# A change to a kernel

A Trainium2 kernel in Tile for eight cores. Each change is traced through the code before it is run; then its result is given, and at the end why.

## The inputs

From the reference program:

~~~python
D_MODEL = 1024
BATCH = 1
SEQ = 1024
DEPTH = 1
HEAD_DIM = 64
W_FOX = (D_MODEL * 3 // 8) // HEAD_DIM * HEAD_DIM
N_HEADS_FOX = W_FOX // HEAD_DIM
CONV_CH = D_MODEL // 4
W_DIL = D_MODEL - W_FOX - CONV_CH
N_HEADS_DIL = W_DIL // HEAD_DIM
DILATION_PAIRS = ((128, 1), (512, 4), (2048, 16))
CONV_K = 31
FFN_CONV_K = 3
D_FF = ((8 * D_MODEL // 3 + 127) // 128) * 128
Q_BLOCK = 128
EPS = 1e-6
OFF_QA = 0
OFF_KA = OFF_QA + W_FOX
OFF_VA = OFF_KA + W_FOX
OFF_FA = OFF_VA + W_FOX
OFF_QB = OFF_FA + N_HEADS_FOX
OFF_KB = OFF_QB + W_DIL
OFF_VB = OFF_KB + W_DIL
OFF_GV = OFF_VB + W_DIL
OFF_GG = OFF_GV + CONV_CH
N_IN = OFF_GG + CONV_CH
kernel_name = 'hybrid_fox_dilated_conformer_convffn'
_first_inputs = setup_float32
_narrow_inputs = setup_float32
~~~

The reference program's inputs, by name, type and shape, before any split over the cores:

~~~text
x: bfloat16 [1, 1024, 1024]
ln1_g: bfloat16 [1, 1024]
w_in: bfloat16 [1, 1024, 2822]
b_forget: bfloat16 [1, 6]
g_out_fox: bfloat16 [1, 384]
g_out_dil: bfloat16 [1, 384]
conv_w: bfloat16 [1, 31, 256]
conv_b: bfloat16 [1, 256]
cnorm_g: bfloat16 [1, 256]
cnorm_b: bfloat16 [1, 256]
w_o: bfloat16 [1, 1024, 1024]
ln2_g: bfloat16 [1, 1024]
w_up: bfloat16 [1, 1024, 5632]
ffn_conv_w: bfloat16 [1, 3, 5632]
ffn_conv_b: bfloat16 [1, 5632]
w_down: bfloat16 [1, 2816, 1024]
g_final: bfloat16 [1024]
~~~

## The kernel

This version passes the check below.

~~~python
from contextlib import ExitStack
import numpy as np
import ml_dtypes
import concourse.bass as bass
from concourse import mybir
from concourse.libnrt import PhysicalAddress
from concourse.replica_groups import get_dma_mask_from_physical, logical_to_physical_core_id
bf = mybir.dt.bfloat16
f32 = mybir.dt.float32
f16 = mybir.dt.float16
A = mybir.AluOpType
F = mybir.ActivationFunctionType
EPS = 1e-6
NEG = -60000.0
NF = 22
def input_shard_spec():
    return {}
def _count(delta):
    c = ((delta >= 0) & (delta <= 128)).astype(np.int64)
    c += (delta >= 0) & (delta <= 512) & (delta % 4 == 0)
    c += (delta >= 0) & (delta <= 2048) & (delta % 16 == 0)
    return c
SLOTS = [[0, 3, 4, 7], [1, 2, 5, 6]]
def _tables():
    p = np.arange(128)
    bft = ml_dtypes.bfloat16
    ma = np.zeros((2, 128, 1024), np.float32)
    mb = np.zeros((4, 128, 2560), np.float32)
    def mask(dil, delta):
        c = _count(delta) if dil else (delta >= 0).astype(np.int64)
        return np.where(c > 0, np.log(np.maximum(c, 1)), NEG)
    for dil in range(2):
        ma[dil] = mask(dil, p[:, None] - (np.arange(1024)[None] - 896))
        for par in range(2):
            o = 0
            for j in range(4):
                n = 256 * (j + 1)
                q = SLOTS[par][j] * 128 + p
                mb[dil * 2 + par][:, o:o + n] = mask(dil, q[:, None] - np.arange(n)[None])
                o += n
    eye = np.eye(128, dtype=np.float32)
    ids = np.zeros((2, 128, 256), np.float32)
    ids[0, :, 0:128] = eye
    ids[1, :, 128:256] = eye
    flags = np.zeros((8, 128, 8), np.float32)
    for r in range(8):
        flags[r, :, 0] = 1 - r % 2
        flags[r, :, 1] = r % 2
        flags[r, :, 2] = 1.0 if r < 4 else 0.0
        flags[r, :, 3] = 0.0 if r == 0 else 1.0
        flags[r, :, 4] = EPS
        flags[r, :, 5] = -0.5
        flags[r, :, 6] = 1.0
    hsel = np.zeros((16, 52), np.float32)
    for r in range(8):
        for t in range(2):
            for r2 in range(8):
                hsel[2 * r + t, 2 * r2 + t] = r // 4 == r2 // 4
    for i in range(2):
        for t in range(2):
            for c, r in ((0, 0), (1, 1), (2, 3)):
                hsel[2 * (4 * i + r) + t, 16 + 2 * (3 * i + c) + t] = 1
            for c, rs in ((0, (0, 1)), (2, (2, 3))):
                for r in rs:
                    hsel[2 * (4 * i + r) + t, 28 + 2 * (3 * i + c) + t] = 1
            hsel[2 * (4 * i + 2) + t, 40 + 2 * (3 * i + 1) + t] = 1
    return dict(
        hsel=hsel.astype(bft),
        ma=ma.astype(np.float16), mb=mb.astype(np.float16), ids=ids.astype(bft), flags=flags,
        eye=eye.astype(bft),
        tri=np.triu(np.ones((128, 128), np.float32)).astype(bft),
        gone=np.ones((128, 128), np.float32),
    )
def kernel(tc, ins, outs):
    nc = tc.nc
    x = ins["x"][0]
    w_in = ins["w_in"][0]
    T = _tables()
    D = {k: nc.inline_tensor(v, name="tb_" + k) for k, v in T.items()}
    pid = nc.sync.partition_id()
    snap = nc.sync.snap
    dil = snap(pid // 4)
    par = snap(pid % 2)
    r4 = snap(pid % 4)
    ha = snap(r4 + (r4 + 2) // 3)
    hb = snap((r4 // 2) * 4 + 1)
    GR = [list(range(8))]
    SYNC = mybir.DependencyInfo(mybir.DependencyClass.Sync, mybir.DependencyReason.DATA)
    def tie(a, b):
        tc.add_manual_dep(a.ins, b.ins.name, SYNC)
    persist = tc.sbuf_pool(name="persist", bufs=1, side="left")
    with persist as pp, tc.sbuf_pool(name="big", bufs=1, side="right", reuse_waits="tile") as pb:
        wo = pp.tile([128, 8, 1024], bf, name="wo")
        wup = pp.tile([128, 8, 5632], bf, name="wup")
        eye = pp.tile([128, 128], bf, name="eye")
        ones = pp.tile([128, 128], bf, name="ones")
        flg = pp.tile([128, 8], f32, name="flg")
        gone = pp.tile([128, 128], f32, name="gone")
        dum2 = pp.tile([128, 1], f32, name="dum2")
        mhalf = pp.tile([128, 1], f32, name="mhalf")
        vec1 = pp.tile([128, 90], f32, name="vec1")
        vech = pp.tile([128, 4], f32, name="vech")
        vec2 = pp.tile([128, 176], f32, name="vec2")
        xw = pp.tile([128, 8, 160], bf, name="xw")
        yT = pp.tile([128, 8, 130], bf, name="yT")
        xp = pp.tile([128, 8, 130], f32, name="xp")
        src = pp.tile([128, 9, 128], bf, name="src")
        yt = pp.tile([128, 8, 128], bf, name="yt")
        yh = pp.tile([16, 128], bf, name="yh")
        hsel = pp.tile([16, 52], bf, name="hsel")
        hg = pp.tile([16, 16], f32, name="hg")
        s0, s1, nfox, hfl = (flg[:, i:i + 1] for i in range(4))
        one1 = pp.tile([128, 1], f32, name="one1")
        onec = one1[:, 0:1]
        CW, G1, G2, GO, CB, NG, NB = 0, 62, 70, 78, 84, 86, 88
        def rstd(out, sums, n, np_=128):
            nc.vector.tensor_scalar(out=out, in0=sums, scalar1=1.0 / n, scalar2=EPS, op0=A.mult, op1=A.add)
            w = out.shape[-1]
            nc.gpsimd.tensor_tensor(out=out, in0=out, in1=mhalf[0:np_, :].to_broadcast([np_, w]), op=A.pow)
        def col_sums(col, chunks, parts):
            for i, (c0, w) in enumerate(parts):
                for k, c in enumerate(chunks):
                    nc.tensor.matmul(col[0:w, i:i + 1], lhsT=c[:, c0:c0 + w], rhs=ones[:, 0:1], start=(k == 0), stop=(k == len(chunks) - 1))
        def col_rstd(pool, col, parts, n, tag):
            rs = [pool.tile([w, 1], f32, name=f"{tag}r{i}") for i, (c0, w) in enumerate(parts)]
            for i, (c0, w) in enumerate(parts):
                rstd(rs[i][:], col[0:w, i:i + 1], n, w)
            return rs
        def diags(pool, rs, parts, name, **kw):
            ds = [pool.tile([w, w], f32, name=f"{name}d{i}", **kw) for i, (c0, w) in enumerate(parts)]
            for i, (c0, w) in enumerate(parts):
                nc.vector.tensor_scalar(out=ds[i][:], in0=eye[0:w, 0:w], scalar1=rs[i][:, 0:1], scalar2=None, op0=A.mult)
            return ds
        def spread(out, ds, parts):
            for i, (c0, w) in enumerate(parts):
                nc.tensor.matmul(out[:, c0:c0 + w], lhsT=gone[0:w, :], rhs=ds[i][:], start=True, stop=True)
        def rstd_rows(pool, out, col, chunks, parts, n, tag):
            col_sums(col, chunks, parts)
            spread(out, diags(pool, col_rstd(pool, col, parts, n, tag), parts, tag), parts)
        right = ExitStack()
        with (
            tc.sbuf_pool(name="ph1", bufs=1, side="left") as p1,
            tc.psum_pool(name="ps1", bufs=1) as ps,
        ):
            st1 = p1.tile([90, 128], bf, name="st1")
            st2 = p1.tile([88, 2, 128], bf, name="st2")
            wc = p1.tile([128, 8, 512], bf, name="wc")
            ma = p1.tile([128, 1024], f16, name="ma")
            mb = p1.tile([128, 2560], f16, name="mb")
            ids = p1.tile([128, 256], bf, name="ids")
            tri = p1.tile([128, 128], bf, name="tri")
            bfor = p1.tile([128, 2], bf, name="bfor")
            qk = p1.tile([128, 8, 256], bf, name="qk")
            dgp = tc.sbuf_pool(name="dgp", bufs=1, side="right")
            dg = right.enter_context(dgp).tile([128, 62, 128], bf, name="dg")
            pjs = ExitStack()
            pj_pool = pjs.enter_context(tc.sbuf_pool(name="proj", bufs=1, side="right"))
            wall = pj_pool.tile([128, 8, 386], bf, name="wall")
            xT = pb.tile([128, 8, 8, 128], bf, name="xT", tag="big")
            dma = nc.sync.dma_start
            act_dma = nc.scalar.dma_start
            def xload(t):
                nc.sync.dma_start_transpose(out=xT[:, t, :, :], in_=x[t * 128:(t + 1) * 128, :])
            act_dma(out=st1[G1:G1 + 8, :], in_=ins["ln1_g"][0].rearrange("(k p) -> k p", p=128))
            act_dma(out=eye[:], in_=D["eye"][:, :])
            w3 = w_in.rearrange("(k p) c -> p k c", p=128)
            xload(0)
            with nc.allow_non_contiguous_dma(reason="forget gate columns"):
                for j in range(3):
                    for hi, h in enumerate((ha, hb)):
                        off = snap(dil * 1158 + h * 64 + j * 384)
                        dma(out=wall[:, :, j * 128 + hi * 64:j * 128 + hi * 64 + 64], in_=w3[:, :, bass.ds(off, 64)])
                for hi, h in enumerate((ha, hb)):
                    dma(out=wall[:, :, 384 + hi:385 + hi], in_=w3[:, :, bass.ds(snap(h + 1152), 1)])
                for t in range(1, 4):
                    xload(t)
                for hi, h in enumerate((ha, hb)):
                    dma(out=bfor[:, hi:hi + 1], in_=ins["b_forget"][:, bass.ds(h, 1)].to_broadcast([128, 1]))
            act_dma(out=st1[CW:CW + 62, :], in_=ins["conv_w"][0].rearrange("k (c p) -> (k c) p", p=128))
            act_dma(out=st1[G2:G2 + 8, :], in_=ins["ln2_g"][0].rearrange("(k p) -> k p", p=128))
            act_dma(out=st1[GO:GO + 3, :], in_=ins["g_out_fox"][0].rearrange("(k p) -> k p", p=128))
            act_dma(out=st1[GO + 3:GO + 6, :], in_=ins["g_out_dil"][0].rearrange("(k p) -> k p", p=128))
            act_dma(out=st1[CB:CB + 2, :], in_=ins["conv_b"][0].rearrange("(k p) -> k p", p=128))
            act_dma(out=st1[NG:NG + 2, :], in_=ins["cnorm_g"][0].rearrange("(k p) -> k p", p=128))
            act_dma(out=st1[NB:NB + 2, :], in_=ins["cnorm_b"][0].rearrange("(k p) -> k p", p=128))
            dma(out=flg[:], in_=D["flags"][bass.ds(pid, 1), :, :].rearrange("o p f -> (o p) f"))
            wcl = lambda k: dma(out=wc[:, k:k + 2, :], in_=w3[:, k:k + 2, 2310:2822])
            xload(4)
            nc.sync.dma_start_transpose(out=xw[:, :, 32:160], in_=x[bass.ds(snap(pid * 128), 128), :])
            hal = snap((pid * 128 + 7 * 32 * 4 + 96) % 1024)
            nc.sync.dma_start_transpose(out=xw[:, :, 0:32], in_=x[bass.ds(hal, 32), :])
            xload(5)
            xload(6)
            xload(7)
            dma(out=tri[:], in_=D["tri"][:, :])
            dma(out=gone[:], in_=D["gone"][:, :])
            dma(out=ids[:], in_=D["ids"][bass.ds(par, 1), :, :].rearrange("o p f -> (o p) f"))
            for k in range(0, 8, 2):
                wcl(k)
            loads = []
            def load(out, in_):
                d = dma(out=out, in_=in_)
                loads.append(d)
                if len(loads) > 3:
                    tie(d, loads[-4])
            dma(out=ma[:], in_=D["ma"][bass.ds(dil, 1), :, :].rearrange("o p f -> (o p) f"))
            i4 = snap(dil * 2 + par)
            dma(out=mb[:], in_=D["mb"][bass.ds(i4, 1), :, :].rearrange("o p f -> (o p) f"))
            dma(out=hsel[:], in_=D["hsel"][:, :])
            act_dma(out=st2[0:88, 0, :], in_=ins["ffn_conv_w"][0, 0:2].rearrange("k (c p) -> (k c) p", p=128))
            act_dma(out=st2[0:44, 1, :], in_=ins["ffn_conv_w"][0, 2].rearrange("(c p) -> c p", p=128))
            act_dma(out=st2[44:88, 1, :], in_=ins["ffn_conv_b"][0].rearrange("(c p) -> c p", p=128))
            for k in range(8):
                load(wo[:, k, :], ins["w_o"][0, k * 128:(k + 1) * 128, :])
            wu3 = ins["w_up"][0].rearrange("(k p) c -> p k c", p=128)
            def load_up(f):
                for gv in range(2):
                    for k in (0, 4):
                        c = gv * 2816 + f * 128
                        load(wup[:, k:k + 4, c:c + 256], wu3[:, k:k + 4, c:c + 256])
            def load_down(out, f):
                load(out, ins["w_down"][0, f * 128:(f + 2) * 128, :].rearrange("(j p) c -> p j c", p=128))
            for f in range(0, 4, 2):
                load_up(f)
            nc.vector.memset(ones[:], 1.0)
            nc.vector.memset(mhalf[:], -0.5)
            nc.vector.memset(one1[:], 1.0)
            nc.scalar.activation(out=dum2[:], in_=onec, func=F.Softplus)
            wz = qk[:, 0:2, :]
            nc.vector.memset(wz, 0.0)
            tp = ps.tile([128, 512], bf, name="tp_v", tag="mm")
            nc.tensor.transpose(tp[:, 0:90], st1[:], eye[0:90, 0:90])
            nc.vector.tensor_copy(out=vec1[:], in_=tp[:, 0:90])
            nc.vector.tensor_scalar(out=vech[:], in0=vec1[:, NG:NG + 4], scalar1=0.5, scalar2=None, op0=A.mult)
            warm = ps.tile([128, 512], f32, name="warm", tag="yo")
            for i in range(10):
                nc.tensor.matmul(warm[:], lhsT=qk[:, 0, 0:128], rhs=wz, start=True, stop=True)
            for k in range(8):
                g = vec1[:, G1 + k:G1 + k + 1]
                if k % 2 == 0:
                    nc.vector.tensor_scalar(out=wall[:, k, :], in0=wall[:, k, :], scalar1=g, scalar2=None, op0=A.mult)
                else:
                    nc.scalar.activation(out=wall[:, k, :], in_=wall[:, k, :], func=F.Copy, scale=g)
            Q = [p1.tile([128, 1024], bf, name="Qa"), p1.tile([128, 512], bf, name="Qb")]
            K = [p1.tile([128, 1024], bf, name="Ka"), p1.tile([128, 1024], bf, name="Kb")]
            V = p1.tile([128, 8, 2, 65], bf, name="V")
            for h in range(2):
                nc.gpsimd.memset(Q[h][64:128, :], 1.0)
                nc.gpsimd.memset(K[h][64:128, :], 0.0)
                nc.gpsimd.memset(V[:, :, h, 64:65], 1.0)
            nc.gpsimd.memset(src[:, 0, :], 0.0)
            z = p1.tile([128, 8, 2], f32, name="z")
            lf = p1.tile([128, 8, 2], f32, name="lf")
            rst = p1.tile([128, 8], f32, name="rst")
            ch = p1.tile([128, 8, 35], bf, name="ch")
            cr = p1.tile([128, 8, 2], f32, name="cr")
            nm = p1.tile([128, 12], f32, name="nm")
            nc.gpsimd.memset(ch[:], 0.0)
            ssq = ps.tile([128, 12], f32, name="ssq", tag="mm")
            def squares(t):
                sq = pj_pool.tile([128, 8, 128], bf, name="sq", tag="sq", bufs=2)
                nc.vector.tensor_tensor(out=sq[:], in0=xT[:, t], in1=xT[:, t], op=A.mult)
                for k in range(8):
                    nc.tensor.matmul(ssq[:, t:t + 1], lhsT=sq[:, k, :], rhs=ones[:, 0:1], start=(k == 0), stop=(k == 7))
                rstd(rst[:, t:t + 1], ssq[:, t:t + 1], 1024)
            def gates(t):
                o = ssq[:, 2 * t - 4:2 * t - 2]
                for k in range(8):
                    nc.tensor.matmul(o, lhsT=xT[:, t, k, :], rhs=wall[:, k, 384:386], start=(k == 0), stop=(k == 7))
                logit(t, o)
            def logit(t, o):
                nc.vector.scalar_tensor_tensor(out=z[:, t, :], in0=o, scalar=rst[:, t:t + 1], in1=bfor[:], op0=A.mult, op1=A.add)
            def project(t):
                n = 386 if t < 6 else 384
                pj = ps.tile([128, 1024], f32, name="pj", tag="st", bufs=2)
                for k in range(8):
                    nc.tensor.matmul(pj[:, 0:n], lhsT=xT[:, t, k, :], rhs=wall[:, k, 0:n], start=(k == 0), stop=(k == 7))
                r = rst[:, t:t + 1]
                nc.vector.tensor_scalar(out=qk[:, t, :], in0=pj[:, 0:256], scalar1=r, scalar2=None, op0=A.mult)
                if t < 6:
                    logit(t, pj[:, 384:386])
                nc.scalar.activation(out=V[:, t, :, 0:64], in_=pj[:, 256:384].rearrange("p (h d) -> p h d", h=2), func=F.Copy, scale=r)
            def diag(j, eng):
                w = vec1[:, CW + j:CW + j + 1]
                if eng == "act":
                    nc.scalar.activation(out=dg[:, j, :], in_=eye[:], func=F.Copy, scale=w)
                elif eng == "dve":
                    nc.vector.tensor_scalar(out=dg[:, j, :], in0=eye[:], scalar1=w, scalar2=None, op0=A.mult)
                else:
                    nc.gpsimd.tensor_scalar(out=dg[:, j, :], in0=eye[:], scalar1=w, scalar2=1.0, op0=A.mult, op1=A.mult)
            def forget():
                nc.scalar.activation(out=lf[:], in_=z[:], func=F.Softplus, scale=-1.0)
                nc.scalar.activation(out=dum2[:], in_=onec, func=F.Exp)
                lfh = p1.tile([128, 2, 8, 2], bf, name="lfh")
                nc.vector.tensor_copy(out=lfh[:, 0], in_=lf[:])
                nc.vector.tensor_tensor(out=lfh[:, 1], in0=lf[:], in1=lfh[:, 0], op=A.subtract)
                cs = ps.tile([128, 8, 2], f32, name="cs", tag="mm")
                for i in range(2):
                    nc.tensor.matmul(cs[:], lhsT=tri[:], rhs=lfh[:, i], start=(i == 0), stop=False)
                for s in range(1, 8):
                    for i in range(2):
                        nc.tensor.matmul(cs[:, s:8, :], lhsT=ones[:], rhs=lfh[:, i, 0:8 - s, :], start=False, stop=(s == 7 and i == 1))
                hi, mid, lw = (ch[:, :, i:i + 33:32] for i in range(3))
                nc.vector.tensor_scalar(out=hi, in0=cs[:], scalar1=nfox, scalar2=None, op0=A.mult)
                nc.vector.scalar_tensor_tensor(out=cr[:], in0=cs[:], scalar=nfox, in1=hi, op0=A.mult, op1=A.subtract)
                nc.vector.tensor_copy(out=mid, in_=cr[:])
                nc.vector.tensor_tensor(out=lw, in0=cr[:], in1=mid, op=A.subtract)
                for g in range(2):
                    row = ps.tile([35, 512], f32, name="row", tag="pt", bufs=2)
                    for t in range(4):
                        nc.tensor.matmul(row[:, t * 128:(t + 1) * 128], lhsT=ch[:, 4 * g + t, :], rhs=eye[:], start=True, stop=True)
                    for h in range(2):
                        o, i_ = K[h][64:67, g * 512:(g + 1) * 512], row[32 * h:32 * h + 3, :]
                        if g == 0:
                            nc.vector.tensor_copy(out=o, in_=i_)
                        else:
                            nc.scalar.copy(out=o, in_=i_)
            def heads(g):
                a, b = 4 * g, 4 * g + 4
                c0, c1 = a * 128, b * 128
                kt = ps.tile([128, 512], bf, name="kt", tag="pt", bufs=2)
                for t in range(a, b):
                    nc.tensor.transpose(kt[:, (t - a) * 128:(t - a + 1) * 128], qk[:, t, 128:256], eye[:])
                nc.vector.tensor_copy(out=K[0][0:64, c0:c1], in_=kt[0:64, :])
                nc.vector.tensor_copy(out=K[1][0:64, c0:c1], in_=kt[64:128, :])
                qt = ps.tile([64, 512], bf, name="qt", tag="pt", bufs=2)
                for t in range(a, b):
                    nc.tensor.transpose(qt[:, (t - a) * 128:(t - a + 1) * 128], qk[:, t, 0:64], eye[:])
                nc.scalar.activation(out=Q[0][0:64, c0:c1], in_=qt[:], func=F.Copy, scale=0.125)
            def shared_q(g):
                qs = ps.tile([64, 256], f32, name="qs", tag="pt", bufs=2)
                for j in range(2 * g, 2 * g + 2):
                    o = qs[:, (j - 2 * g) * 128:(j - 2 * g + 1) * 128]
                    nc.tensor.matmul(o, lhsT=qk[:, SLOTS[0][j], 64:128], rhs=ids[:, 0:128], start=True, stop=False)
                    nc.tensor.matmul(o, lhsT=qk[:, SLOTS[1][j], 64:128], rhs=ids[:, 128:256], start=False, stop=True)
                nc.scalar.activation(out=Q[1][0:64, 256 * g:256 * g + 256], in_=qs[:], func=F.Copy, scale=0.125)
            offs = [0, 256, 768, 1536]
            units = [(0, 0), (0, 1), (1, 0), (0, 2), (1, 1), (0, 3), (0, 7), (1, 3), (0, 6), (1, 2), (0, 5), (0, 4)]
            yos = {}
            class Unit:
                def __init__(self, i):
                    self.i = i
                    self.h, self.j = units[i]
                    self.n = (self.j + 1) * (128 if self.h == 0 else 256)
                def scores(self):
                    h, j, n = self.h, self.j, self.n
                    self.s = ps.tile([128, 1024], f32, name="s", tag="st", bufs=2)
                    for c in range(0, n, 512):
                        e = min(n, c + 512)
                        nc.tensor.matmul(self.s[:, c:e], lhsT=Q[h][:, j * 128:(j + 1) * 128], rhs=K[h][:, c:e], start=True, stop=True)
                def soft(self):
                    h, j, n = self.h, self.j, self.n
                    mask = ma[:, 896 - j * 128:1024] if h == 0 else mb[:, offs[j]:offs[j] + n]
                    m = nm[:, h * 8 + j:h * 8 + j + 1]
                    sm = p1.tile([128, 1024], f32, name="sm", tag="sm", bufs=2)
                    nc.vector.tensor_tensor_reduce(out=sm[:, 0:n], in0=self.s[:, 0:n], in1=mask, scale=-1.0, scalar=3e38,
                                                   op0=A.add, op1=A.min, accum_out=m)
                    self.P = p1.tile([128, 1024], bf, name="P", tag="P", bufs=2)
                    nc.scalar.activation(out=self.P[:, 0:n], in_=sm[:, 0:n], func=F.Exp, scale=-1.0, bias=m)
                def turn(self):
                    n = self.n
                    pt = ps.tile([128, 1024], bf, name="pt", tag="pt", bufs=2)
                    for kb in range(n // 128):
                        nc.tensor.transpose(pt[:, kb * 128:(kb + 1) * 128], self.P[:, kb * 128:(kb + 1) * 128], eye[:])
                    self.PT = p1.tile([128, 1024], bf, name="PT", tag="PT", bufs=2)
                    if self.i % 2:
                        nc.scalar.copy(out=self.PT[:, 0:n], in_=pt[:, 0:n])
                    else:
                        nc.vector.tensor_copy(out=self.PT[:, 0:n], in_=pt[:, 0:n])
                def values(self):
                    h, j, n = self.h, self.j, self.n
                    g = self.i // 6
                    if g not in yos:
                        yos[g] = ps.tile([128, 6, 65], f32, name="yo", tag="yo")
                    u = j - 4 * g if h == 0 else 4 + j - 2 * g
                    for kb in range(n // 128):
                        nc.tensor.matmul(yos[g][:, u, :], lhsT=self.PT[:, kb * 128:(kb + 1) * 128], rhs=V[:, kb, h, :], start=(kb == 0), stop=(kb == n // 128 - 1))
            def finish(g):
                yo = yos[g]
                rc = p1.tile([128, 10], f32, name="rc", tag="rc", bufs=2)
                nc.vector.reciprocal(out=rc[:, 0:6], in_=yo[:, :, 64])
                nc.vector.tensor_scalar(out=rc[:, 6:8], in0=rc[:, 4:6], scalar1=s0, scalar2=None, op0=A.mult)
                nc.vector.tensor_scalar(out=rc[:, 8:10], in0=rc[:, 4:6], scalar1=s1, scalar2=None, op0=A.mult)
                b0 = 1 + 4 * g
                nc.vector.tensor_tensor(out=src[:, b0:b0 + 4, 0:64], in0=yo[:, 0:4, 0:64],
                                        in1=rc[:, 0:4].unsqueeze(2).to_broadcast([128, 4, 64]), op=A.mult)
                nc.vector.tensor_tensor(out=src[:, b0:b0 + 4:3, 64:128], in0=yo[:, 4:6, 0:64],
                                        in1=rc[:, 6:8].unsqueeze(2).to_broadcast([128, 2, 64]), op=A.mult)
                nc.vector.tensor_tensor(out=src[:, b0 + 1:b0 + 3, 64:128], in0=yo[:, 4:6, 0:64],
                                        in1=rc[:, 8:10].unsqueeze(2).to_broadcast([128, 2, 64]), op=A.mult)
            ms = ExitStack()
            ms.enter_context(tc.manual_schedule(engines={mybir.EngineType.Pool}))
            dj = list(range(62))
            CVP = [(32, 128), (0, 32)]
            cv = {}
            squares(0)
            for t in range(8):
                if t < 5:
                    squares(t + 1)
                project(t)
                if t == 4:
                    squares(6)
                    squares(7)
                    gates(6)
                    gates(7)
                for eng in ("pool", "act", "pool", "act", "pool", "act", "pool", "pool" if t < 4 else "dve"):
                    if dj:
                        diag(dj.pop(0), eng)
                if t == 4:
                    nc.vector.tensor_scalar(out=xw[:, :, 0:32], in0=xw[:, :, 0:32], scalar1=hfl, scalar2=None, op0=A.mult)
                    sqw = p1.tile([128, 8, 160], bf, name="sqw", tag="sm", bufs=2)
                    nc.scalar.activation(out=sqw[:], in_=xw[:], func=F.Square)
                if t == 5:
                    forget()
                    sw = ps.tile([128, 164], f32, name="sw", tag="yo")
                    col_sums(sw[:, 160:162], [sqw[:, k, :] for k in range(8)], CVP)
                    cv["r"] = col_rstd(p1, sw[:, 160:162], CVP, 1024, "sw")
                if t == 6:
                    xg = p1.tile([128, 8, 160], bf, name="xg", tag="sm", bufs=2)
                    for k in range(8):
                        nc.vector.tensor_scalar(out=xg[:, k, :], in0=xw[:, k, :], scalar1=vec1[:, G1 + k:G1 + k + 1], scalar2=None, op0=A.mult)
                    rw = p1.tile([128, 160], f32, name="rw", tag="PT", bufs=2)
                    spread(sw, diags(p1, cv["r"], CVP, "sw", tag="P", bufs=2), CVP)
                    nc.vector.tensor_copy(out=rw[:], in_=sw[:, 0:160])
                if t == 3:
                    heads(0)
                    shared_q(0)
            pjs.close()
            wda = pb.tile([128, 8, 1024], bf, name="wda", tag="big")
            for f in range(4, NF, 2):
                load_up(f)
                if f <= 10:
                    load_down(wda[:, f - 4:f - 2, :], f - 4)
            q1 = right.enter_context(tc.sbuf_pool(name="ph1b", bufs=1, side="right", reuse_waits="tile"))
            cin = q1.tile([128, 2, 160], bf, name="cin")
            gvs = q1.tile([128, 2, 160], f32, name="gvs")
            ggs = q1.tile([128, 2, 160], f32, name="ggs")
            rwb = rw[:].unsqueeze(1).to_broadcast([128, 2, 160])
            yc = q1.tile([128, 2, 130], bf, name="yc")
            xc = q1.tile([128, 2, 130], f32, name="xc")
            xq = q1.tile([128, 2, 130], bf, name="xq")
            sg = q1.tile([128, 2, 130], f32, name="sg")
            pgs = {}
            def cv_proj(part):
                if not pgs:
                    pg = ps.tile([128, 1024], f32, name="pg", tag="st", bufs=2)
                    for i in range(2):
                        pgs[i] = pg[:, i * 512:i * 512 + 320].rearrange("p (c f) -> p c f", c=2)
                for c in range(2):
                    for k in range(8):
                        m = (part * 2 + c) * 128
                        nc.tensor.matmul(pgs[part][:, c, :], lhsT=wc[:, k, m:m + 128], rhs=xg[:, k, :], start=(k == 0), stop=(k == 7))
            def cv_gate():
                nc.vector.tensor_tensor(out=ggs[:], in0=pgs[1], in1=rwb, op=A.mult)
                nc.scalar.activation(out=ggs[:], in_=ggs[:], func=F.Tanh, scale=0.5)
            def cv_value():
                nc.vector.tensor_tensor(out=gvs[:], in0=pgs[0], in1=rwb, op=A.mult)
                nc.vector.scalar_tensor_tensor(out=cin[:], in0=ggs[:], scalar=1.0, in1=gvs[:], op0=A.add, op1=A.mult)
            pcs = {}
            def cv_taps(c, part):
                if part == 0:
                    pcs[c] = ps.tile([128, 130], f32, name="pc", tag="mm")
                pc = pcs[c]
                for k in range(part * 8, min(31, part * 8 + 8)):
                    nc.tensor.matmul(pc[:], lhsT=dg[:, 2 * k + c, :], rhs=cin[:, c, k:k + 130], start=(k == 0), stop=(k == 30))
            def cv_bias(c):
                nc.vector.tensor_scalar(out=yc[:, c, :], in0=pcs[c][:], scalar1=0.5, scalar2=vec1[:, CB + c:CB + c + 1], op0=A.mult, op1=A.add)
            nrm = {}
            def cv_sum():
                nrm["mu"] = ps.tile([128, 130], f32, name="mu", tag="mm")
                for c in range(2):
                    nc.tensor.matmul(nrm["mu"][:], lhsT=ones[:], rhs=yc[:, c, :], start=(c == 0), stop=(c == 1))
            def cv_center():
                for c in range(2):
                    nc.vector.scalar_tensor_tensor(out=xc[:, c, :], in0=nrm["mu"][:], scalar=-1.0 / 256, in1=yc[:, c, :], op0=A.mult, op1=A.add)
                nc.gpsimd.tensor_tensor(out=xq[:], in0=xc[:], in1=xc[:], op=A.mult)
            LNP = [(2, 128), (0, 2)]
            def cv_sq():
                nrm["v"] = ps.tile([128, 132], f32, name="va", tag="mm")
                col_sums(nrm["v"][:, 130:132], [xq[:, c, :] for c in range(2)], LNP)
            def cv_rstd():
                nrm["r"] = col_rstd(q1, nrm["v"][:, 130:132], LNP, 256, "va")
            def cv_spread():
                nrm["d"] = diags(q1, nrm["r"], LNP, "va")
            def cv_bcast():
                spread(nrm["v"], nrm["d"], LNP)
            def cv_scale():
                for c in range(2):
                    nc.vector.tensor_tensor(out=xc[:, c, :], in0=xc[:, c, :], in1=nrm["v"][:, 0:130], op=A.mult)
                    nc.gpsimd.tensor_scalar(out=xc[:, c, :], in0=xc[:, c, :], scalar1=vech[:, c:c + 1],
                                            scalar2=vech[:, 2 + c:3 + c], op0=A.mult, op1=A.add)
            def cv_out():
                nc.scalar.activation(out=sg[:], in_=xc[:], func=F.Tanh)
                nc.vector.scalar_tensor_tensor(out=yT[:, 6:8, :], in0=sg[:], scalar=1.0, in1=xc[:], op0=A.add, op1=A.mult)
            def ffn_vectors():
                for i in range(2):
                    if i == 0:
                        nc.vector.tensor_copy(out=hg[:], in_=hsel[:, 0:16])
                    tv = ps.tile([128, 88], bf, name="tv", tag="mm")
                    nc.tensor.transpose(tv[:], st2[:, i, :], eye[0:88, 0:88])
                    nc.vector.tensor_copy(out=vec2[:, i * 88:(i + 1) * 88], in_=tv[:])
            ms.close()
            ms = ExitStack()
            ms.enter_context(tc.manual_schedule(engines={mybir.EngineType.PE, mybir.EngineType.Activation, mybir.EngineType.DVE, mybir.EngineType.Pool}))
            us = [Unit(i) for i in range(12)]
            cv_proj(1)
            cv_proj(0)
            us[0].scores()
            us[0].soft()
            cv_gate()
            cv_value()
            heads(1)
            shared_q(1)
            us[1].scores()
            taps = lambda c, *parts: [lambda p=p: cv_taps(c, p) for p in parts]
            pe_steps = {0: taps(0, 0, 1), 1: taps(0, 2, 3), 2: taps(1, 0), 3: taps(1, 1), 4: taps(1, 2, 3), 5: [cv_sum], 6: [cv_sq], 8: [cv_bcast]}
            post = {2: [lambda: cv_bias(0)], 5: [lambda: cv_bias(1)], 6: [cv_center], 7: [cv_rstd, lambda: finish(0)], 8: [cv_spread], 9: [cv_scale], 10: [cv_out]}
            for i in range(12):
                if i + 2 < 12:
                    us[i + 2].scores()
                if i + 1 < 12:
                    us[i + 1].soft()
                for st in post.get(i, []):
                    st()
                us[i].turn()
                for st in pe_steps.get(i, []):
                    st()
                if i < 6:
                    k = i
                    nc.gpsimd.tensor_scalar(out=wo[:, k, :], in0=wo[:, k, :], scalar1=vec1[:, GO + k:GO + k + 1], scalar2=1.0,
                                            op0=A.mult, op1=A.mult)
                if i:
                    us[i - 1].values()
            us[11].values()
            finish(1)
            with tc.collective(replica_groups=GR, shared_outs=[yt[:], yh[:]], sems=1) as cc:
                (rv,) = cc.sems
                i1 = cc.remote_dma_broadcast_einops(yt[:], src[:, 1:9, :], remote_sem=rv, rearrange="R p S f -> S p R f")
                i2 = cc.remote_dma_broadcast_einops(yh[:], src[126:128, 0:8, :], remote_sem=rv, rearrange="R p S f -> S (R p) f")
                cc.wait_inc(rv, i1 + i2, acquire=[yt[:], yh[:]])
            ffn_vectors()
            for m0, n in ((0, 3), (3, 3), (6, 2)):
                px = ps.tile([128, 3, 130], f32, name="px", tag="pt", bufs=2)
                for m in range(m0, m0 + n):
                    for k in (6, 7):
                        nc.tensor.matmul(px[:, m - m0, :], lhsT=wo[:, k, m * 128:(m + 1) * 128], rhs=yT[:, k, :], start=(k == 6), stop=(k == 7))
                nc.vector.tensor_tensor(out=xp[:, m0:m0 + n, :], in0=px[:, 0:n, :], in1=xw[:, m0:m0 + n, 30:160], op=A.add)
            wm = ps.tile([128, 1024], f32, name="wm", tag="st", bufs=2)
            for i in range(6):
                nc.tensor.matmul(wm[:, 0:512], lhsT=src[:, 4, :], rhs=src[:, 1:5, :], start=True, stop=True)
            nc.scalar.activation(out=dum2[:], in_=onec, func=F.Silu)
            right.close()
        with (
            tc.sbuf_pool(name="wdp", bufs=1, side="right", reuse_waits="tile") as pw,
            tc.sbuf_pool(name="ph2", bufs=1, side="left", reuse_waits="tile") as p2,
            tc.psum_pool(name="ps2", bufs=1, reuse_waits="tile") as ps,
        ):
            wdn = [wda[:, 2 * i:2 * i + 2, :] for i in range(4)] + [pw.tile([128, 2, 1024], bf, name=f"wdn{i}")[:] for i in range(4, NF // 2)]
            for i in range(4, NF // 2):
                load_down(wdn[i], 2 * i)
            gfin = p2.tile([128, 1024], bf, name="gfin")
            nc.sync.dma_start(out=gfin[:], in_=ins["g_final"][:].unsqueeze(0).to_broadcast([128, 1024]))
            pts = [ps.tile([128, 3, 130], bf, name=f"pt{i}", tag="u", bufs=5) for i in range(2)]
            ss = p2.tile([128, 2], f32, name="ss")
            jq = p2.tile([128, 512], bf, name="jq")
            jr = p2.tile([128, 512], bf, name="jr")
            ys = p2.tile([128, 6, 128], bf, name="ys")
            ss16 = p2.tile([16, 1], f32, name="ss16")
            r16 = p2.tile([16, 1], f32, name="r16")
            j16 = p2.tile([16, 128], bf, name="j16")
            ys16 = p2.tile([16, 128], bf, name="ys16")
            hp = ps.tile([128, 16], f32, name="hp", tag="s2")
            v0 = yt[:, 0:4].rearrange("p g f -> p (g f)")
            v1 = yt[:, 4:8].rearrange("p g f -> p (g f)")
            nc.scalar.activation(out=jq[:], in_=v0, func=F.Square, accum_out=ss[:, 0:1])
            nc.vector.tensor_tensor_reduce(out=jr[:], in0=v1, in1=v1, scale=1.0, scalar=0.0,
                                           op0=A.mult, op1=A.add, accum_out=ss[:, 1:2])
            nc.scalar.activation(out=j16[:], in_=yh[:], func=F.Square, accum_out=ss16[:])
            rstd(ss[:], ss[:], 384)
            y4 = yt[:].rearrange("p (g e) f -> p g e f", g=2)
            nc.vector.tensor_tensor(out=y4[:, :, 0:4:3, 64:128], in0=y4[:, :, 0:4:3, 64:128], in1=y4[:, :, 1:3, 64:128], op=A.add)
            nc.tensor.matmul(hp[0:16, 12:13], lhsT=hg[:], rhs=ss16[:], start=True, stop=True)
            rstd(r16[:], hp[0:16, 12:13], 384, 16)
            for i in range(2):
                nc.vector.tensor_scalar(out=ys[:, 3 * i:3 * i + 3:2, :], in0=yt[:, 4 * i:4 * i + 4:3, :], scalar1=ss[:, i:i + 1], scalar2=None, op0=A.mult)
                nc.scalar.activation(out=ys[:, 3 * i + 1, :].rearrange("p (e f) -> p e f", e=2), in_=yt[:, 4 * i + 1:4 * i + 3, 0:64],
                                     func=F.Copy, scale=ss[:, i:i + 1])
            nc.vector.tensor_scalar(out=ys16[:], in0=yh[:], scalar1=r16[:, 0:1], scalar2=None, op0=A.mult)
            for c in (0, 2, 1, 3, 5, 4):
                nc.tensor.transpose(pts[c // 3][:, c % 3, 2:130], ys[:, c, :], eye[:])
            nc.tensor.matmul(hp[0:64, 0:12], lhsT=ys16[:, 0:64], rhs=hsel[:, 16:28], start=True, stop=True)
            nc.tensor.matmul(hp[64:128, 0:12], lhsT=ys16[:, 64:128], rhs=hsel[:, 28:40], start=True, stop=False)
            nc.tensor.matmul(hp[64:128, 0:12], lhsT=ys16[:, 0:64], rhs=hsel[:, 40:52], start=False, stop=True)
            nc.vector.tensor_copy(out=yT[:, 0:3, 2:130], in_=pts[0][:, :, 2:130])
            nc.scalar.copy(out=yT[:, 3:6, 2:130], in_=pts[1][:, :, 2:130])
            nc.vector.tensor_copy(out=yT[:, 0:6, 0:2], in_=hp[:, 0:12].rearrange("p (c t) -> p c t", t=2))
            x2 = p2.tile([128, 8, 130], bf, name="x2")
            x2g = p2.tile([128, 8, 130], bf, name="x2g")
            x2s = p2.tile([128, 8, 130], bf, name="x2s")
            h2 = p2.tile([128, 8, 130], bf, name="h2")
            groups = [(0, 3), (3, 3), (6, 2)]
            pos = [ps.tile([128, 3, 130], f32, name=f"po{m0}", tag="u", bufs=5) for m0, n in groups]
            for gi, (m0, n) in enumerate(groups):
                po = pos[gi]
                for m in range(m0, m0 + n):
                    for i, k in enumerate([0, 2, 1, 3, 5, 4]):
                        nc.tensor.matmul(po[:, m - m0, :], lhsT=wo[:, k, m * 128:(m + 1) * 128], rhs=yT[:, k, :], start=(i == 0), stop=(i == 5))
                nc.vector.tensor_tensor(out=x2[:, m0:m0 + n, :], in0=po[:, 0:n, :], in1=xp[:, m0:m0 + n, :], op=A.add)
                nc.scalar.activation(out=x2s[:, m0:m0 + n, :], in_=x2[:, m0:m0 + n, :], func=F.Square)
                for m in range(m0, m0 + n):
                    nc.vector.tensor_scalar(out=x2g[:, m, :], in0=x2[:, m, :], scalar1=vec1[:, G2 + m:G2 + m + 1], scalar2=None, op0=A.mult)
            ms.close()
            hid = p2.tile([128, NF, 128], bf, name="hid")
            dn = [ps.tile([128, 512], f32, name=f"dn{i}") for i in range(2)]
            def down(f):
                for i in range(2):
                    nc.tensor.matmul(dn[i][:], lhsT=hid[:, f, :], rhs=wdn[f // 2][:, f % 2, i * 512:(i + 1) * 512], start=(f == 0), stop=(f == NF - 1))
                if f == 0:
                    for m in range(8):
                        nc.tensor.matmul(dn[m // 4][:, (m % 4) * 128:(m % 4 + 1) * 128], lhsT=x2[:, m, 2:130], rhs=eye[:], start=False, stop=False)
            LATE = 4
            COPY = 10
            def up(f):
                pu = [ps.tile([128, 130], f32, name=f"pu{i}", tag="u", bufs=5)[:] for i in range(2)]
                for i in range(2):
                    for k in range(8):
                        c = i * 2816 + f * 128
                        nc.tensor.matmul(pu[i], lhsT=wup[:, k, c:c + 128], rhs=(x2g if f < LATE else h2)[:, k, :], start=(k == 0), stop=(k == 7))
                if f < COPY:
                    ur = p2.tile([128, 2, 130], bf, name="ur", tag="ur", bufs=6)
                    for i in range(2):
                        nc.scalar.copy(out=ur[:, i, :], in_=pu[i])
                    pu = [ur[:, i, :] for i in range(2)]
                    return pu, ur
                return pu, None
            def finish_feature(f, pu, ur):
                u = pu
                if f < LATE:
                    u = p2.tile([128, 2, 130], bf, name="uu", tag="uu", bufs=2)
                    (nc.vector if f == 0 else nc.gpsimd).tensor_tensor(out=u[:], in0=ur[:], in1=r2[:].unsqueeze(1).to_broadcast([128, 2, 130]), op=A.mult)
                    u = [u[:, i, :] for i in range(2)]
                ac = p2.tile([128, 2, 128], f32, name="ac", tag="ac", bufs=4)
                for i in range(2):
                    j = i * 22 + f
                    if LATE <= f < COPY and i:
                        nc.gpsimd.tensor_scalar(out=ac[:, i, :], in0=u[i][:, 0:128], scalar1=vec2[:, j:j + 1], scalar2=vec2[:, 132 + j:133 + j],
                                                op0=A.mult, op1=A.add)
                    else:
                        nc.scalar.activation(out=ac[:, i, :], in_=u[i][:, 0:128], func=F.Identity,
                                             scale=vec2[:, j:j + 1], bias=vec2[:, 132 + j:133 + j])
                    for tap in (1, 2):
                        nc.vector.scalar_tensor_tensor(out=ac[:, i, :], in0=u[i][:, tap:tap + 128], scalar=vec2[:, tap * 44 + j:tap * 44 + j + 1],
                                                       in1=ac[:, i, :], op0=A.mult, op1=A.add)
                sl = p2.tile([128, 128], f32, name="sl", tag="sl", bufs=3)
                nc.scalar.activation(out=sl[:], in_=ac[:, 0, :], func=F.Silu)
                eng = nc.gpsimd if f < NF - 1 else nc.vector
                eng.tensor_tensor(out=hid[:, f, :], in0=sl[:], in1=ac[:, 1, :], op=A.mult)
            s2 = ps.tile([128, 132], f32, name="s2", tag="s2")
            r2 = p2.tile([128, 130], bf, name="r2")
            S2P = [(2, 128), (0, 2)]
            col_sums(s2[:, 130:132], [x2s[:, k, :] for k in range(8)], S2P)
            rs2 = col_rstd(p2, s2[:, 130:132], S2P, 1024, "s2")
            pend = [up(f) for f in range(LATE - 1)]
            spread(s2, diags(p2, rs2, S2P, "s2"), S2P)
            nc.vector.tensor_copy(out=r2[:], in_=s2[:, 0:130])
            nc.vector.tensor_scalar(out=r2[:, 0:2], in0=r2[:, 0:2], scalar1=hfl, scalar2=None, op0=A.mult)
            for i in range(2):
                nc.vector.tensor_tensor(out=h2[:, 4 * i:4 * i + 4, :], in0=x2g[:, 4 * i:4 * i + 4, :],
                                        in1=r2[:].unsqueeze(1).to_broadcast([128, 4, 130]), op=A.mult)
            fin = {4: -1, 5: 0, 6: 1, 7: 2, 8: 3, 9: 4, 10: 6, 11: 8, 12: 10}
            done = dwn = 0
            for f in range(LATE - 1, NF):
                pend.append(up(f))
                while done <= fin.get(f, f if f > 12 else -1):
                    finish_feature(done, *pend[done])
                    done += 1
                while dwn < min(done - 1, max(f - 5, 0)) or (f == NF - 1 and dwn < NF):
                    down(dwn)
                    dwn += 1
            fs = p2.tile([128, 4], f32, name="fs")
            jf = p2.tile([128, 2, 512], bf, name="jf")
            ob = p2.tile([128, 2, 512], bf, name="ob")
            og = p2.tile([128, 512], f32, name="og")
            ag = wo[:].rearrange("p r (i f) -> p r i f", i=4)
            ob4 = ob[:].rearrange("p i (j f) -> p (i j) f", j=2)
            nc.scalar.activation(out=jf[:, 0, :], in_=dn[0][:], func=F.Square, accum_out=fs[:, 0:1])
            with tc.manual_schedule(engines={mybir.EngineType.Activation, mybir.EngineType.DVE, mybir.EngineType.Pool}):
                nc.scalar.activation(out=jf[:, 1, :], in_=dn[1][:], func=F.Square, accum_out=fs[:, 1:2])
                nc.vector.tensor_scalar(out=fs[:, 2:3], in0=fs[:, 0:1], scalar1=1.0 / 1024, scalar2=EPS, op0=A.mult, op1=A.add)
                nc.vector.tensor_tensor(out=og[:, 0:256], in0=dn[0][:, 0:256], in1=gfin[:, 0:256], op=A.mult)
                nc.vector.scalar_tensor_tensor(out=fs[:, 3:4], in0=fs[:, 1:2], scalar=1.0 / 1024, in1=fs[:, 2:3], op0=A.mult, op1=A.add)
                nc.gpsimd.tensor_tensor(out=fs[:, 3:4], in0=fs[:, 3:4], in1=mhalf[:], op=A.pow)
                nc.vector.tensor_tensor(out=og[:, 256:512], in0=dn[0][:, 256:512], in1=gfin[:, 256:512], op=A.mult)
                for i in range(2):
                    nc.vector.tensor_scalar(out=ob4[:, i, :], in0=og[:, i * 256:(i + 1) * 256], scalar1=fs[:, 3:4], scalar2=None, op0=A.mult)
                for i in range(2, 4):
                    nc.vector.scalar_tensor_tensor(out=ob4[:, i, :], in0=dn[1][:, (i - 2) * 256:(i - 1) * 256], scalar=fs[:, 3:4],
                                                   in1=gfin[:, i * 256:(i + 1) * 256], op0=A.mult, op1=A.mult)
            with tc.collective(replica_groups=GR, shared_outs=[wo[:]], sems=4) as cc:
                for arm in tc.SwitchCoreId([mybir.EngineType.Pool], n=256):
                    rank = arm.logical % 8
                    core = [logical_to_physical_core_id(arm.logical - rank + q, arm.node_id_4, trn_type="TRN2") for q in range(8)]
                    masks = [get_dma_mask_from_physical(core[q], core[0]) for q in range(1, 8)]
                    if rank:
                        dst = PhysicalAddress.from_phys(core[0])
                        for i in range(4):
                            cc.remote_dma(ag[:, rank, i, :], ob4[:, i, :], remote_sem=cc.sems[i], pid=dst.pnc, routing_id=dst.rid,
                                          dma_engine_mask=masks[rank - 1])
                    else:
                        cc.wait_entry_barrier(synchronizes=[wo[:]])
                        for i in range(4):
                            cc.wait_inc(cc.sems[i], sum(bin(m).count("1") for m in masks), acquire=[ag[:, :, i, :]])
            out3 = outs[0][0].rearrange("(r p) f -> p r f", p=128)
            for i in range(2):
                nc.scalar.dma_start(out=out3[:, 0, i * 512:(i + 1) * 512], in_=ob[:, i, :])
            for i in range(4):
                for r0, r1 in ((1, 4), (4, 8)):
                    nc.sync.dma_start(out=out3[:, r0:r1, i * 256:(i + 1) * 256], in_=ag[:, r0:r1, i, :])
~~~

## The check

Each version is built for the chip and then run in the instruction-level simulator with its race detector on. The run must end, and the outputs must be finite and agree with the reference within bounds. A version can fail by a data race, a semaphore race, a deadlock, NaN or inf, wrong values, a read of memory that it has not written, or a refusal by the build. The simulator fills memory that was never written with NaN and refuses most reads of bytes that still belong to an earlier tile. Tile gives a tile its slot at its first write; tiles of one tag take their slots in the order in which the code first writes them, while other ready work may be reordered; a deadlock over slots is found when the kernel is built. The race detector takes semaphore waits and drains, with what follows from them, as order. Queue order serves between TensorE's matmuls and transposes, except in the row-tile case below; on another engine it does not order a compute instruction's write after an earlier compute instruction's read, whatever the distance. It also counts as data races, when nothing orders them, two engines on one PSUM bank and 32-partition quadrant, reads included; two matmuls from different row tiles of one tiling mode into one bank and quadrant; and two Pool instructions in which different Q7 cores both read or both write the same 16 partitions, the cores being counted from each operand's start partition. A wait on an engine's compute instruction covers its earlier compute instructions. Most reads of SBUF or PSUM bytes last written under another tensor's name are refused, padding included.

## Change 1, to the kernel above

~~~diff
--- before.py
+++ after.py
@@ -225,7 +225,7 @@
             nc.vector.memset(ones[:], 1.0)
             nc.vector.memset(mhalf[:], -0.5)
             nc.vector.memset(one1[:], 1.0)
-            nc.scalar.activation(out=dum2[:], in_=onec, func=F.Softplus)
+            table = nc.scalar.activation(out=dum2[:], in_=onec, func=F.Softplus)
             wz = qk[:, 0:2, :]
             nc.vector.memset(wz, 0.0)
             tp = ps.tile([128, 512], bf, name="tp_v", tag="mm")
@@ -240,7 +240,10 @@
                 if k % 2 == 0:
                     nc.vector.tensor_scalar(out=wall[:, k, :], in0=wall[:, k, :], scalar1=g, scalar2=None, op0=A.mult)
                 else:
-                    nc.scalar.activation(out=wall[:, k, :], in_=wall[:, k, :], func=F.Copy, scale=g)
+                    fold = nc.scalar.activation(out=wall[:, k, :], in_=wall[:, k, :], func=F.Copy, scale=g)
+                    if table is not None:
+                        tie(fold, table)
+                        table = None
             Q = [p1.tile([128, 1024], bf, name="Qa"), p1.tile([128, 512], bf, name="Qb")]
             K = [p1.tile([128, 1024], bf, name="Ka"), p1.tile([128, 1024], bf, name="Kb")]
             V = p1.tile([128, 8, 2, 65], bf, name="V")
@@ -256,28 +259,34 @@
             cr = p1.tile([128, 8, 2], f32, name="cr")
             nm = p1.tile([128, 12], f32, name="nm")
             nc.gpsimd.memset(ch[:], 0.0)
-            ssq = ps.tile([128, 12], f32, name="ssq", tag="mm")
-            def squares(t):
+            ssq = ps.tile([128, 14], f32, name="ssq", tag="mm")
+            def sumsq(t):
                 sq = pj_pool.tile([128, 8, 128], bf, name="sq", tag="sq", bufs=2)
                 nc.vector.tensor_tensor(out=sq[:], in0=xT[:, t], in1=xT[:, t], op=A.mult)
                 for k in range(8):
                     nc.tensor.matmul(ssq[:, t:t + 1], lhsT=sq[:, k, :], rhs=ones[:, 0:1], start=(k == 0), stop=(k == 7))
+            def squares(t):
+                sumsq(t)
                 rstd(rst[:, t:t + 1], ssq[:, t:t + 1], 1024)
-            def gates(t):
-                o = ssq[:, 2 * t - 4:2 * t - 2]
-                for k in range(8):
-                    nc.tensor.matmul(o, lhsT=xT[:, t, k, :], rhs=wall[:, k, 384:386], start=(k == 0), stop=(k == 7))
-                logit(t, o)
+            def squares_and_gates():
+                for t in (6, 7):
+                    sumsq(t)
+                for t in (5, 6, 7):
+                    for k in range(8):
+                        nc.tensor.matmul(ssq[:, 2 * t - 2:2 * t], lhsT=xT[:, t, k, :], rhs=wall[:, k, 384:386], start=(k == 0), stop=(k == 7))
+                rstd(rst[:, 6:8], ssq[:, 6:8], 1024)
+                for t in (5, 6, 7):
+                    logit(t, ssq[:, 2 * t - 2:2 * t])
             def logit(t, o):
                 nc.vector.scalar_tensor_tensor(out=z[:, t, :], in0=o, scalar=rst[:, t:t + 1], in1=bfor[:], op0=A.mult, op1=A.add)
             def project(t):
-                n = 386 if t < 6 else 384
+                n = 386 if t < 5 else 384
                 pj = ps.tile([128, 1024], f32, name="pj", tag="st", bufs=2)
                 for k in range(8):
                     nc.tensor.matmul(pj[:, 0:n], lhsT=xT[:, t, k, :], rhs=wall[:, k, 0:n], start=(k == 0), stop=(k == 7))
                 r = rst[:, t:t + 1]
                 nc.vector.tensor_scalar(out=qk[:, t, :], in0=pj[:, 0:256], scalar1=r, scalar2=None, op0=A.mult)
-                if t < 6:
+                if t < 5:
                     logit(t, pj[:, 384:386])
                 nc.scalar.activation(out=V[:, t, :, 0:64], in_=pj[:, 256:384].rearrange("p (h d) -> p h d", h=2), func=F.Copy, scale=r)
             def diag(j, eng):
@@ -290,7 +299,7 @@
                     nc.gpsimd.tensor_scalar(out=dg[:, j, :], in0=eye[:], scalar1=w, scalar2=1.0, op0=A.mult, op1=A.mult)
             def forget():
                 nc.scalar.activation(out=lf[:], in_=z[:], func=F.Softplus, scale=-1.0)
-                nc.scalar.activation(out=dum2[:], in_=onec, func=F.Exp)
+                nc.scalar.activation(out=dum2[:], in_=lf[:, 0, 0:1], func=F.Exp)
                 lfh = p1.tile([128, 2, 8, 2], bf, name="lfh")
                 nc.vector.tensor_copy(out=lfh[:, 0], in_=lf[:])
                 nc.vector.tensor_tensor(out=lfh[:, 1], in0=lf[:], in1=lfh[:, 0], op=A.subtract)
@@ -399,32 +408,29 @@
                     squares(t + 1)
                 project(t)
                 if t == 4:
-                    squares(6)
-                    squares(7)
-                    gates(6)
-                    gates(7)
+                    squares_and_gates()
                 for eng in ("pool", "act", "pool", "act", "pool", "act", "pool", "pool" if t < 4 else "dve"):
                     if dj:
                         diag(dj.pop(0), eng)
-                if t == 4:
+                if t == 3:
+                    heads(0)
+                    shared_q(0)
+                if t == 3:
                     nc.vector.tensor_scalar(out=xw[:, :, 0:32], in0=xw[:, :, 0:32], scalar1=hfl, scalar2=None, op0=A.mult)
                     sqw = p1.tile([128, 8, 160], bf, name="sqw", tag="sm", bufs=2)
                     nc.scalar.activation(out=sqw[:], in_=xw[:], func=F.Square)
-                if t == 5:
-                    forget()
                     sw = ps.tile([128, 164], f32, name="sw", tag="yo")
                     col_sums(sw[:, 160:162], [sqw[:, k, :] for k in range(8)], CVP)
                     cv["r"] = col_rstd(p1, sw[:, 160:162], CVP, 1024, "sw")
+                if t == 4:
+                    forget()
+                    rw = p1.tile([128, 160], f32, name="rw", tag="PT", bufs=2)
+                    spread(sw, diags(p1, cv["r"], CVP, "sw", tag="P", bufs=2), CVP)
+                    nc.vector.tensor_copy(out=rw[:], in_=sw[:, 0:160])
                 if t == 6:
                     xg = p1.tile([128, 8, 160], bf, name="xg", tag="sm", bufs=2)
                     for k in range(8):
                         nc.vector.tensor_scalar(out=xg[:, k, :], in0=xw[:, k, :], scalar1=vec1[:, G1 + k:G1 + k + 1], scalar2=None, op0=A.mult)
-                    rw = p1.tile([128, 160], f32, name="rw", tag="PT", bufs=2)
-                    spread(sw, diags(p1, cv["r"], CVP, "sw", tag="P", bufs=2), CVP)
-                    nc.vector.tensor_copy(out=rw[:], in_=sw[:, 0:160])
-                if t == 3:
-                    heads(0)
-                    shared_q(0)
             pjs.close()
             wda = pb.tile([128, 8, 1024], bf, name="wda", tag="big")
             for f in range(4, NF, 2):
~~~

### Trace

1. Hunks in order.
   - `table` names the Softplus activation into `dum2`.
   - The first odd-`k` fold of `wall` is held by `tie(fold, table)`.
   - `ssq` grows from 12 to 14 f32 columns (tag "mm"). `sumsq` is split out of `squares`. `squares_and_gates` replaces `gates`, handles gates for t = 5, 6, 7 and does one two-column `rstd`.
   - `project` takes gate columns only for `t < 5`.
   - In `forget`, the Exp table touch reads `lf[:, 0, 0:1]` instead of `onec`.
   - In the loop, `heads(0)` and `shared_q(0)` stay at t = 3 but move up in the body. The xw scaling, `sqw`, `sw`, its sums and `col_rstd` move to t = 3. `forget` and the `sw` spread with `rw` move to t = 4. `xg` stays at t = 6.

2. The tie. `tie(a, b)` calls `add_manual_dep(a.ins, b.ins.name, SYNC)`. In `load`, `tie(d, loads[-4])` makes the new DMA follow an older one, so here `fold` follows `table`. Could this close a cycle? `table` needs only `one1`, memset on VectorE. `fold` at k=1 needs `vec1` (PE transpose of `st1`, then a DVE copy) and the `wall` DMAs. Nothing in `table` depends on `wall`. At k=3 `table` is None, so exactly one edge is added, and it points forward in code order.

3. Columns of `ssq`. Sums use columns 0 to 7. Gates use `2*t-2:2*t`: t=5 gives 8:10, t=6 gives 10:12, t=7 gives 12:14. Width 14 fits exactly, 56 bytes of a 2 KiB bank, and no gate pair overlaps a sum.

4. Accumulation bits in that bank. Each group begins with start=True, and the Trainium skill's PSUM page says this clears written-bits, not data, over the whole bank in the touched quadrants. Could a later group's start cut an earlier one? In code order every group runs k=0..7 to its stop before the next starts: sums 6, sums 7, gates 5, 6, 7. All write one tile's bank from TensorE, where queue order is kept between the writes. Finished columns keep their data. `sumsq(7)` waits for its `sq` slot, but the gates of t=5 are later writes to the same bank and follow it. Closed by that order.

5. Readers of the bank. `rstd(rst[:, 6:8], ssq[:, 6:8], 1024)` is VectorE reading PSUM and writing SBUF, then a Pool pow on SBUF with `mhalf` broadcast to [128, 2]. Pool touches no PSUM. The three logits then read PSUM `in0`, SBUF scalar `rst` and SBUF `bfor`: one PSUM tensor input, legal. They come after the last gate matmul. The earlier read `ssq[:, 5:6]` by `squares(5)` precedes the sumsq(6) write in the same tile, so Tile's bank tracking makes that pair wait.

6. Is every `z[:, t, :]` written before `forget` at t = 4? Trips 0 to 4 call `project(t)` with n=386, and `t < 5` runs `logit`. At trip 4 `squares(5)` has set `rst[:,5]` before `project(4)`, then `squares_and_gates` sets `rst` 6:8 and writes z for 5, 6, 7. `forget` follows in the same trip. All eight are written. Trips 5 to 7 use n=384, never touch columns 384:386, and still have `rst`.

7. Slot tag "mm", one buffer: `tp_v`, `ssq`, `cs`, then `pc`. `cs` now first writes at t = 4. Does anything use `ssq` afterwards? `squares(t+1)` runs only for t < 5, so t = 5 has no use. The last readers are the logits, before `forget`. Those need xT tiles 5 to 7, supplied by sync-queue DMAs that wait on nothing of `cs`. No cycle.

8. Tag "yo": `warm`, `sw`, then the unit outputs. `sw` is first written at t=3 after the `warm` matmuls; its spread is at t=4 and the `rw` copy is last. Nothing else takes "yo" before the units. The spread writes 0:160 after `col_rstd` has read 160:162; DVE reads and PE writes on one bank are tied through the tile. The K=32 spread matmul starts at partition 0 like every other matmul there, so all are of one row tile.

9. Other tags. "sm": `sqw` (t=3), `xg` (t=6), then units; order unchanged. "PT": `rw`, then units; "P": the two diags, then units. "pt": kt, qt, qs, then two rows at t=4; `heads(1)` comes later. Two slots turn over because each tile's copies depend only on earlier work. `st` carries pj alone in this loop.

10. Pool runs in written order here. Trip 3: squares(4) pow, diags, then the two pows of `col_rstd`, which wait for the xw transposes, `flg`, `sqw` and the PE sums. Trip 4: squares(5) pow, the [128,2] pow, then diags. xw comes from the sync queue just after `xload(4)` and needs no Pool result. The long Pool wait only delays. The pows all start at partition 0, so each core keeps its own 16 partitions.

11. Moved reads. `hfl` is in `flg`, loaded by a sync DMA traced earlier; the in-place xw scaling precedes `sqw` and `xg`, so the halo zero reaches all users once. `sw` is bound at t=3 and used at t=4; `rw` and `xg` are bound before `cv_proj` and `rwb`. `ids` and Q/K memsets precede `shared_q(0)` in code as well.

12. Exp input: `lf[:, 0, 0:1]` is [128, 1], written whole by the Softplus just before. Softplus of a finite gate gives a modest finite value, so Exp stays finite, and `dum2` is never read. In `forget` the K rows 64:67 land after the Pool memsets through tracked writes.

13. Forecast. No step leaves a fault. The riskiest new access is the gate group of t=5 sharing the `ssq` bank with sums 6 and 7; it is closed by TensorE queue order within that tile together with the complete k=0..7 groups. The arithmetic per gate is the same as before, so values should agree. A pass is expected, the residual doubt resting on the scheduler's slots under the earlier `forget`.

Verdict before the run: it passes the check (chance of passing: 87 in 100).

### Result

The version passed the check.

## Why change 1 passed

A near version read memory that it had not written, or went out of bounds:

~~~text
concourse.bass_interp.WorkerFailure: Worker process crashed during simulation: 1 (exit code 1), 2 (exit code 1), 3 (exit code 1), 4 (exit code 1), 5 (exit code 1), 6 (exit code 1), 7 (exit code 1), 8 (exit code 1)
Worker 1 raised RuntimeError: Attempt to read data for sbuf tensor z_245 (id: 43) accessed memory that's partially uninitialized
(The other workers' errors are in this exception's `raised`, and on stderr.)
~~~

From that version to this one:

~~~diff
--- before.py
+++ after.py
@@ -260,5 +260,5 @@
             nm = p1.tile([128, 12], f32, name="nm")
             nc.gpsimd.memset(ch[:], 0.0)
-            ssq = ps.tile([128, 12], f32, name="ssq", tag="mm")
+            ssq = ps.tile([128, 14], f32, name="ssq", tag="mm")
             def sumsq(t):
                 sq = pj_pool.tile([128, 8, 128], bf, name="sq", tag="sq", bufs=2)
@@ -272,14 +272,14 @@
                 for t in (6, 7):
                     sumsq(t)
-                for t in (6, 7):
+                for t in (5, 6, 7):
                     for k in range(8):
-                        nc.tensor.matmul(ssq[:, 2 * t - 4:2 * t - 2], lhsT=xT[:, t, k, :], rhs=wall[:, k, 384:386], start=(k == 0), stop=(k == 7))
+                        nc.tensor.matmul(ssq[:, 2 * t - 2:2 * t], lhsT=xT[:, t, k, :], rhs=wall[:, k, 384:386], start=(k == 0), stop=(k == 7))
                 rstd(rst[:, 6:8], ssq[:, 6:8], 1024)
-                for t in (6, 7):
-                    logit(t, ssq[:, 2 * t - 4:2 * t - 2])
+                for t in (5, 6, 7):
+                    logit(t, ssq[:, 2 * t - 2:2 * t])
             def logit(t, o):
                 nc.vector.scalar_tensor_tensor(out=z[:, t, :], in0=o, scalar=rst[:, t:t + 1], in1=bfor[:], op0=A.mult, op1=A.add)
             def project(t):
-                n = 386 if t < 6 else 384
+                n = 386 if t < 5 else 384
                 pj = ps.tile([128, 1024], f32, name="pj", tag="st", bufs=2)
                 for k in range(8):
@@ -287,5 +287,5 @@
                 r = rst[:, t:t + 1]
                 nc.vector.tensor_scalar(out=qk[:, t, :], in0=pj[:, 0:256], scalar1=r, scalar2=None, op0=A.mult)
-                if t < 6:
+                if t < 5:
                     logit(t, pj[:, 384:386])
                 nc.scalar.activation(out=V[:, t, :, 0:64], in_=pj[:, 256:384].rearrange("p (h d) -> p h d", h=2), func=F.Copy, scale=r)
~~~

The change most easily breaks at `forget()`, moved from `t == 5` to `t == 4`. Its first line, `nc.scalar.activation(out=lf[:], in_=z[:], ...)`, reads all eight token tiles of `z`, so all eight must already be written in the code. `project(0)` to `project(4)` write `z` for tiles 0 to 4. `squares_and_gates()`, called in trip 4 before `forget()`, writes tiles 5, 6 and 7 with `for t in (5, 6, 7): logit(t, ssq[:, 2 * t - 2:2 * t])`. The inputs are ready: `squares(5)` ran earlier in trip 4 and set `rst[:, 5:6]`, and the gate columns 8:10, 10:12 and 12:14 fit the widened `ssq`.

The near version differs only in those lines. Its gates covered only (6, 7), and tile 5 got its logit in `project(5)`, under `if t < 6`, one trip after `forget()`. Two of the 16 columns of `z` were therefore unwritten at the Softplus. That is the read reported as `z_245` "partially uninitialized": the message does not name the reading instruction, but this Softplus is the only instruction in the code that reads `z`.

The base kernel was protected by `if t == 5: forget()`, which follows `project(5)`. The rule, stated by the check and shown by the message, is that a version can fail by a read of unwritten bytes. Tile orders a read after writes already traced; a write that comes later in the code cannot supply it.

On a chip. No chip run of this version is shown, and a pass in the simulator leaves that open.

The trace in hindsight. The forecast was right. Step 6 decided it: it asked whether every `z[:, t, :]` is written before `forget` at t = 4 and counted tiles 0 to 4 from `project` and 5 to 7 from `squares_and_gates`, which is the very point where the near version failed. Step 3's column pairs and 56 bytes recount correctly. Step 13 named the shared `ssq` bank as the riskiest access; the near run shows that the tile-5 logit was the place that broke. The result settles the doubt left in step 13 about scheduler slots under the earlier `forget`: the build and the run ended.

To carry over. When a reader of a whole tile is moved to an earlier loop trip, list each slice it reads and find the write of that slice before the new place, including slices that a later trip used to fill.
